# A change to a kernel

A Trainium2 kernel in Tile. Each change is traced through the code before it is run; then its result is given, and at the end why.

## The inputs

From the reference program:

~~~python
D_MODEL = 1024
BATCH = 1
SEQ = 1024
DEPTH = 2
N_MIXERS = 2
A_HEADS = 8
A_HEAD_DIM = 128
A_WIDTH = A_HEADS * A_HEAD_DIM
A_KV_LATENT = 256
IDX_HEADS = 8
IDX_DIM = 64
TOPK_MAX = 256
Q_BLOCK = 128
A_IN_COLS = A_WIDTH + A_KV_LATENT + IDX_HEADS * IDX_DIM + IDX_DIM + IDX_HEADS + A_WIDTH
B_HEADS = 4
B_WIDTH = 2 * D_MODEL
B_V_DIM = B_WIDTH // B_HEADS
B_QK_DIM = B_V_DIM // 2
B_QK_COLS = 2 * B_HEADS * B_QK_DIM
CONV_WIDTH = 4
CHUNK = 64
B_IN_COLS = B_QK_COLS + B_WIDTH + 2 * B_HEADS + B_WIDTH + B_WIDTH
N_A_LAYERS = (DEPTH + 1) // 2
N_B_LAYERS = DEPTH // 2
DEEPNORM_ALPHA = (2 * DEPTH) ** 0.25
DEEPNORM_BETA = (8 * DEPTH) ** -0.25
NORM_EPS = 1e-5
kernel_name = "dsa_mlstm_interleaved_deepnorm"
_drawn_inputs = setup_inputs
def setup_inputs(seed: int = 0) -> dict:
    key = jax.random.key(seed)
    ks = jax.random.split(key, 20)
    f32 = jnp.float32
    def nrm(k, shape, scale):
        return jax.random.normal(k, shape, f32) * scale
    nA, nB = N_A_LAYERS, N_B_LAYERS
    return {
        "x": nrm(ks[0], (BATCH, SEQ, D_MODEL), 1.0),
        "a_w_in": nrm(ks[1], (nA, D_MODEL, A_IN_COLS), D_MODEL ** -0.5),
        "a_kv_norm_g": 1.0 + nrm(ks[2], (nA, A_KV_LATENT), 0.02),
        "a_w_uk": nrm(ks[3], (nA, A_HEADS, A_HEAD_DIM, A_KV_LATENT), A_KV_LATENT ** -0.5),
        "a_w_uv": nrm(ks[4], (nA, A_HEADS, A_KV_LATENT, A_HEAD_DIM), A_KV_LATENT ** -0.5),
        "a_w_out": nrm(ks[5], (nA, A_WIDTH, D_MODEL), A_WIDTH ** -0.5 * DEEPNORM_BETA),
        "a_ln_g": 1.0 + nrm(ks[6], (nA, D_MODEL), 0.02),
        "a_ln_b": nrm(ks[7], (nA, D_MODEL), 0.02),
        "b_w_in": nrm(ks[8], (nB, D_MODEL, B_IN_COLS), D_MODEL ** -0.5),
        "b_i_bias": nrm(ks[9], (nB, B_HEADS), 0.1),
        "b_f_bias": jnp.linspace(3.0, 6.0, B_HEADS, dtype=f32)[None, :] + nrm(ks[10], (nB, B_HEADS), 0.1),
        "b_conv_w": nrm(ks[11], (nB, CONV_WIDTH, B_QK_COLS), CONV_WIDTH ** -0.5),
        "b_conv_b": nrm(ks[12], (nB, B_QK_COLS), 0.02),
        "b_head_norm_g": 1.0 + nrm(ks[13], (nB, B_HEADS, B_V_DIM), 0.02),
        "b_w_out": nrm(ks[14], (nB, B_WIDTH, D_MODEL), B_WIDTH ** -0.5 * DEEPNORM_BETA),
        "b_ln_g": 1.0 + nrm(ks[15], (nB, D_MODEL), 0.02),
        "b_ln_b": nrm(ks[16], (nB, D_MODEL), 0.02),
    }
def setup_inputs(seed=0):
    import zlib
    import numpy as np
    out = dict(_drawn_inputs(seed))
    spreads = {}
    factors = {'a_kv_norm_g': 8.0,
     'a_ln_g': 2.698,
     'b_i_bias': 200.0,
     'b_conv_b': 47.271,
     'b_head_norm_g': 85.546,
     'b_ln_g': 23.449,
     'b_ln_b': 23.425,
     'a_ln_b': 3.792}
    for name, (base, spread) in spreads.items():
        noise = np.random.default_rng([zlib.crc32(name.encode()), seed]).standard_normal(out[name].shape)
        drawn = base * np.exp(spread * noise) if base else spread * noise
        out[name] = __import__('jax').numpy.asarray(drawn.astype(out[name].dtype))
    for name, factor in factors.items():
        out[name] = (out[name] * factor).astype(out[name].dtype)
    return out
~~~

## The kernel

This version passes the check below. Parts that the changes do not touch are left out, as marked.

~~~python
from contextlib import ExitStack
import numpy as np
import concourse.bacc as bacc
import concourse.bass as bass
import concourse.tile as tile
from concourse import mybir
from concourse._compat import with_exitstack
from concourse.masks import make_identity
F32 = mybir.dt.float32
F32R = mybir.dt.float32r
BF16 = mybir.dt.bfloat16
I32 = mybir.dt.int32
AF = mybir.ActivationFunctionType
OP = mybir.AluOpType
T, D = 1024, 1024
NB = 8
EPS = 1e-5
ALPHA = float(4 ** 0.25)
KTOP = 256
A_H, A_HD, A_C = 8, 128, 256
I_H, I_D = 8, 64
B_H, B_QK, B_V = 4, 256, 512
BIG = 1e30
FILL = -1e38
@with_exitstack
def trunk(ctx, tc, I, out):
    nc = tc.nc
    PE, DVE, ACT, POOL, SP = nc.tensor, nc.vector, nc.scalar, nc.gpsimd, nc.sync
    consts = ctx.enter_context(tc.tile_pool(name="consts", bufs=1))
    dram = ctx.enter_context(tc.tile_pool(name="dram", bufs=1, space=bass.MemoryType.DRAM))
    ps = ctx.enter_context(tc.tile_pool(name="ps", bufs=1, space=bass.MemoryType.PSUM))
    xp = ctx.enter_context(tc.tile_pool(name="xp", bufs=16))
    wctx = ExitStack()
    wp = wctx.enter_context(tc.tile_pool(name="wp", bufs=3))
    def ps_a(name="pa"):
        return ps.tile([128, 512], F32, name=name, tag="a", bufs=4)
    def ps_y(name="py"):
        return ps.tile([128, 2, 512], F32, name=name, tag="y", bufs=2)
    def slab(name, dt=F32, shape=(128, 1024)):
        return xp.tile(list(shape), dt, name=name, tag="x", bufs=16)
    def f32(ap):
        return ap.bitcast(F32)
    def split_sb(src, h, l, eng=None):
        ACT.activation(h, src, AF.Copy)
        (eng or DVE).tensor_tensor(l, src, f32(h), op=OP.subtract)
    def mm3(o, sh, sl, mh, ml, start, stop):
        PE.matmul(o, lhsT=sh, rhs=mh, start=start, stop=False)
        PE.matmul(o, lhsT=sh, rhs=ml, start=False, stop=False)
        PE.matmul(o, lhsT=sl, rhs=mh, start=False, stop=stop)
    def load_w(src, shape, pool_l=False):
        st = wp.tile(list(shape), F32, name="w_st", tag="st", bufs=2)
        h = wp.tile(list(shape), F32R, name="w_h", tag="wh", bufs=3)
        l = wp.tile(list(shape), F32R, name="w_l", tag="wl", bufs=3)
        SP.dma_start(st[:], src)
        ACT.activation(h[:], st[:], AF.Copy)
        (POOL if pool_l else DVE).tensor_tensor(l[:], st[:], f32(h[:]), op=OP.subtract)
        return h, l
    ident = consts.tile([128, 128], F32, name="ident")
    make_identity(nc, ident)
    def rsqrt(x, n, pool, pre):
        t = pool.tile([128, n], I32, name=pre + "t", tag=pre + "t", bufs=2)
        y = pool.tile([128, n], F32, name=pre + "y", tag=pre + "y", bufs=2)
        u = pool.tile([128, n], F32, name=pre + "u", tag=pre + "u", bufs=2)
        DVE.tensor_scalar(t[:], x.bitcast(I32), 1, None, op0=OP.logical_shift_right)
        DVE.tensor_scalar(y[:].bitcast(I32), t[:], -1.0, 1597463007.0, op0=OP.mult, op1=OP.add)
        for i in range(3):
            DVE.tensor_tensor(u[:], y[:], y[:], op=OP.mult)
            DVE.scalar_tensor_tensor(u[:], u[:], -0.5, x, op0=OP.mult, op1=OP.mult)
            DVE.scalar_tensor_tensor(y[:], u[:], 1.5, y[:], op0=OP.add, op1=OP.mult)
        return y
    def rsqrt_act(x, pool, pre):
        y = pool.tile([128, 1], F32, name=pre + "y", tag=pre + "y", bufs=2)
        u = pool.tile([128, 1], F32, name=pre + "u", tag=pre + "u", bufs=2)
        ACT.activation(u[:], x, AF.Sqrt)
        DVE.reciprocal(y[:], u[:])
        DVE.tensor_tensor(u[:], y[:], y[:], op=OP.mult)
        DVE.scalar_tensor_tensor(u[:], u[:], -0.5, x, op0=OP.mult, op1=OP.mult)
        DVE.scalar_tensor_tensor(y[:], u[:], 1.5, y[:], op0=OP.add, op1=OP.mult)
        return y
    qctx = ExitStack()
    qp = qctx.enter_context(tc.tile_pool(name="qp", bufs=8, side="right"))
    actx = ExitStack()
    ap_ = actx.enter_context(tc.tile_pool(name="ap", bufs=1))
    z_dram = dram.tile([A_H, 128, 1024], F32, name="z_dram")
    xh_dram = dram.tile([NB, 128, 1024], F32, name="xh_dram")
    kv_g = consts.tile([128, 2], F32, name="kv_g")
# ... lines 87 to 90 left out
    def acc_view(c, hf, m):
        return yq[c][:m, hf, :] if c < 2 else aq[c - 2][hf][:m, :]
    zero = ap_.tile([128, 512], BF16, name="zero", tag="z", bufs=2)
# ... lines 94 to 96 left out
    for k in range(8):
        xs = ap_.tile([128, 1024], F32, name="xs", tag="p", bufs=4)
        st = wp.tile([128, 456], F32, name="w_st", tag="st", bufs=2)
        wh = wp.tile([128, 456], F32R, name="w_h", tag="wh", bufs=3)
        wl = wp.tile([128, 456], F32R, name="w_l", tag="wl", bufs=3)
# ... lines 102 to 117 left out
    def proj_T(src, pool_l=False):
        wh, wl = load_w(src, [128, 8, 128], pool_l)
        y = ps_y()
        for k in range(8):
            for hf in range(2):
                s = slice(hf * 512, hf * 512 + 512)
                mm3(y[:, hf, :], wh[:, k, :], wl[:, k, :], xh[k][:, s], xl[k][:, s], k == 0, k == 7)
        return y[:].rearrange("p a b -> p (a b)")
    qs = [qp.tile([128, 1024], F32R, name="qs", tag="q", bufs=8) for _ in range(8)]
    def stack_q(j, parts):
        for odd in range(2):
            q = qs[2 * j + odd]
            hp = slice(64, 128) if odd else slice(0, 64)
            lp = slice(0, 64) if odd else slice(64, 128)
            for src, t0, n in parts:
                o = slice(t0, t0 + n)
                ACT.activation(q[hp, o], src[hp], AF.Copy)
                DVE.tensor_tensor(q[lp, o], src[hp], f32(q[hp, o]), op=OP.subtract)
    KH = ap_.tile([128, 1024], F32R, name="KH", tag="c", bufs=4)
    KL = ap_.tile([128, 1024], F32R, name="KL", tag="c", bufs=4)
    wrow = ap_.tile([128, 1024], F32, name="wrow", tag="p", bufs=4)
# ... lines 139 to 152 left out
    wcol = consts.tile([128, 8, 8], F32, name="wcol")
# ... lines 154 to 157 left out
    nd = ap_.tile([128, 1024], F32, name="nd", tag="p", bufs=4)
    POOL.iota(nd[:], pattern=[[1, 1024]], base=-896, channel_multiplier=-1,
              allow_small_or_imprecise_dtypes=True)
    M = [ap_.tile([128, 128 * (b + 1)], F32, name=f"M{b}", tag=f"M{b}") for b in range(NB)]
# ... lines 162 to 166 left out
    def scores(b):
        n = 128 * (b + 1)
        nch = 1 if n <= 512 else 2
        w = n // nch
        for ch in range(nch):
            o = slice(ch * w, ch * w + w)
            for h in range(8):
                a = ps_a("sc")
                q = qs[h][:, b * 128:b * 128 + 128]
                PE.matmul(a[:, :w], lhsT=q, rhs=KH[:, o], start=True, stop=False)
                PE.matmul(a[:, :w], lhsT=q, rhs=KL[:, o], start=False, stop=True)
                if h % 2 == 0:
                    r2 = ap_.tile([128, 2, 512], F32, name="r", tag="z", bufs=2)
                r = r2[:, h % 2, :]
                ACT.activation(r[:, :w], a[:, :w], AF.Relu)
                if h == 0:
                    DVE.tensor_scalar(M[b][:, o], r[:, :w], wcol[:, b, h:h + 1], None, op0=OP.mult)
                else:
                    DVE.scalar_tensor_tensor(M[b][:, o], r[:, :w], wcol[:, b, h:h + 1], M[b][:, o],
                                             op0=OP.mult, op1=OP.add)
        POOL.affine_select(M[b][:, n - 128:n], M[b][:, n - 128:n], pattern=[[-1, 128]],
                           compare_op=OP.is_ge, fill=FILL, base=0, channel_multiplier=1)
    def z_unit(h):
        y = proj_T(I["w_z"][h], True)
        z = ap_.tile([128, 1024], F32, name="zs", tag="p", bufs=4)
        ACT.activation(z[:], y, AF.Silu)
        SP.dma_start(z_dram[h], z[:])
    sel_state = {}
    def sel_init(g, blocks, on_act):
        n = len(blocks)
        cand = ap_.tile([128, n], I32, name=f"cand{g}", tag=f"cand{g}")
        cnt = ap_.tile([128, n], F32, name=f"cnt{g}", tag=f"cnt{g}")
        t = ap_.tile([128, n], I32, name=f"selt{g}", tag=f"selt{g}")
        junk = ap_.tile([128, 1024], BF16, name="junk", tag="tl" if on_act else "th", bufs=4)
        POOL.memset(junk[:, 0:1], 0.0)
        DVE.memset(cand[:], 0)
        sel_state[g] = (blocks, on_act, cand, cnt, t, junk)
    def sel_step(g, bit):
        blocks, on_act, cand, cnt, t, junk = sel_state[g]
        for i, b in enumerate(blocks):
            j = junk[:, :128 * (b + 1)]
            if on_act:
# ... lines 209 to 227 left out
    def wide():
        return ap_.tile([128, 1024], F32, name="wide", tag="z", bufs=2)
    def sel_final(g):
# ... lines 231 to 233 left out
        gt = ap_.tile([128, n], F32, name=f"gt{g}", tag=f"cnt{g}")
        def count(thr, op):
            for i, b in enumerate(blocks):
                DVE.tensor_scalar(junk[:, :128 * (b + 1)], M[b][:], thr[:, i:i + 1], None,
                                  op0=op, op1=OP.add, accum_out=gt[:, i:i + 1])
        if on_act:
            nx = ap_.tile([128, n], F32, name=f"nx{g}", tag=f"nx{g}")
            pr = ap_.tile([128, n], I32, name=f"pr{g}", tag=f"pr{g}")
# ... lines 242 to 248 left out
        need = ap_.tile([128, n], F32, name=f"need{g}", tag=f"selt{g}")
        DVE.tensor_scalar(need[:], gt[:], -1.0, float(KTOP), op0=OP.mult, op1=OP.add)
        for i, b in enumerate(blocks):
            w = 128 * (b + 1)
            eq, pf = (wide()[:, :w] for _ in range(2))
# ... lines 254 to 261 left out
    ckss = ap_.tile([128, 8], F32, name="ckss", tag="ckss")
    def ckv_a():
        w = [load_w(I["w_ckv"][i], [128, 4, 256], True) for i in range(2)]
        for tp in range(4):
            if tp % 2 == 0:
                ckf.append(ap_.tile([128, 4, 256], F32, name="ckf", tag="z", bufs=2))
# ... lines 268 to 279 left out
    def ckv_b():
        nonlocal ckh, ckl
        ckh = [ap_.tile([128, 1024], F32R, name="ckh", tag="c", bufs=4) for _ in range(2)]
        ckl = [ap_.tile([128, 1024], F32R, name="ckl", tag="c", bufs=4) for _ in range(2)]
# ... lines 284 to 301 left out
    def q_unit(h):
        y = proj_T(I["w_q"][h], True)
        q[h] = qp.tile([128, 1024], F32, name="qf", tag="q", bufs=8)
        ACT.activation(q[h][:], y, AF.Copy, scale=float(A_HD ** -0.5 * 2.0 ** (h + 1)))
    kT, V, Vf, uw = {}, {}, {}, {}
    def load_u(p):
        uw[p] = load_w(I["w_ukv"][p], [128, 2, 2, 256])
# ... lines 309 to 322 left out
    def v_piece(p, i):
# ... lines 324 to 329 left out
        if i == 0:
            Vf[p] = ap_.tile([128, 4, 256], F32, name="vf", tag="z", bufs=2)
# ... lines 332 to 343 left out
    def q_split(h, eng=POOL):
        qh, ql = slab("qh", F32R), slab("ql", F32R)
        split_sb(q[h][:], qh[:], ql[:], eng)
        qsp[h] = (qh, ql)
    og = [None] * 8
    def z_load(h):
        og[h] = qp.tile([128, 1024], F32, name="og", tag="q", bufs=8)
        SP.dma_start(og[h][:], z_dram[h])
    PR = {}
    pcnt = []
    def soft(h, g):
# ... lines 355 to 357 left out
        P = []
        for b in (2 * g, 2 * g + 1):
# ... lines 360 to 370 left out
            if i < 4:
                p = ap_.tile([128, 1024], F32, name="p", tag="p", bufs=4)
            else:
                p = wp.tile([128, 1024], F32, name="p", tag=("wh", "wl")[i - 4], bufs=3)
            pv = p[:, :n].rearrange("p (a b) -> p a b", a=nch)
            mx = ap_.tile([128, 1], F32, name="mx", tag="mx", bufs=4)
            sm = ap_.tile([128, 1], F32, name="sm", tag="sm", bufs=4)
# ... lines 378 to 386 left out
    def attend(h, g):
        P = PR.pop((h, g))
# ... lines 389 to 391 left out
        for jp in range(g + 1):
# ... lines 393 to 401 left out
            th = ap_.tile([128, 512], F32R, name="pth", tag="th", bufs=4)
            tl = ap_.tile([128, 512], F32R, name="ptl", tag="tl", bufs=4)
# ... lines 404 to 406 left out
            if last:
                pf = ap_.tile([128, 128], F32, name="pf", tag="pf", bufs=3)
# ... lines 409 to 419 left out
        DVE.tensor_tensor(og[h][:, t], o[:, :256], og[h][:, t], op=OP.mult)
    for i, b in enumerate((7, 4, 3, 6, 2, 5)):
        scores(b)
        z_unit(i)
# ... lines 424 to 453 left out
    soft(*steps[1])
    for i, (h, g) in enumerate(steps):
        if i + 2 < len(steps):
            soft(*steps[i + 2])
# ... lines 458 to 462 left out
    x2p = x2ctx.enter_context(tc.tile_pool(name="x2p", bufs=16))
    lctx = ExitStack()
    lp = lctx.enter_context(tc.tile_pool(name="lp", bufs=1))
    lnA = consts.tile([128, 2, 8], F32, name="lnA")
    SP.dma_start(lnA[:], I["a_lnT"])
    W = []
    for k in range(8):
        st = wp.tile([128, 1024], F32, name="w_st", tag="st", bufs=2)
# ... lines 471 to 475 left out
    def x2tile(name, dt=F32R):
        return x2p.tile([128, 4, 512], dt, name=name, tag="x2", bufs=8)
    X1 = [[(x2tile("x1h"), x2tile("x1l")) for _ in range(2)] for _ in range(2)]
    x1 = [[tuple(v[:, k % 4, :] for v in X1[k // 4][i]) for i in range(2)] for k in range(8)]
    def ln_stats(r, pool, pre):
        st = pool.tile([128, 2, 6], F32, name=pre + "st", tag=pre + "st", bufs=2)
        mv = pool.tile([128, 2], F32, name=pre + "mv", tag=pre + "mv", bufs=2)
        for i in range(2):
            DVE.bn_stats(st[:, i, :], r[:, i * 512:i * 512 + 512])
        DVE.bn_aggr(mv[:], st[:].rearrange("p a b -> p (a b)"))
        DVE.tensor_scalar(mv[:, 1:2], mv[:, 1:2], EPS, None, op0=OP.add)
        return mv, rsqrt_act(mv[:, 1:2], pool, pre + "r")
    for b in range(NB):
        t = slice(b * 128, b * 128 + 128)
        xr = lp.tile([128, 1024], F32, name="xr", tag="xr", bufs=1)
        SP.dma_start(xr[:], I["x"][t, :])
        oh = wp.tile([128, 8, 128], F32R, name="oh", tag="wh", bufs=3)
        ol = wp.tile([128, 8, 128], F32R, name="ol", tag="wl", bufs=3)
# ... lines 494 to 500 left out
        r = lp.tile([128, 1024], F32, name="r", tag="r", bufs=2)
# ... lines 502 to 522 left out
    vb = vctx.enter_context(tc.tile_pool(name="vb", bufs=1, side="right"))
    bp = bctx.enter_context(tc.tile_pool(name="bp", bufs=1, side="right"))
    X_dram = dram.tile([B_H, NB, 128, 2312], F32, name="X_dram")
    qk_dram = dram.tile([B_H, 128, 4, 1024], F32, name="qk_dram")
    G_dram = dram.tile([B_H, NB, 128, 4, 128], F32, name="G_dram")
    D_dram = dram.tile([B_H, 128, 1024], F32, name="D_dram")
    row_dram = dram.tile([2, B_H, 1024], F32, name="row_dram")
    r_dram = dram.tile([NB, 128, 1024], F32, name="r_dram")
    dec_dram = dram.tile([2, B_H, NB], F32, name="dec_dram")
    conv_w = consts.tile([128, 16, 4], F32, name="conv_w")
    SP.dma_start(conv_w[:], I["conv_w"])
    conv_b = consts.tile([128, 16], F32, name="conv_b")
    SP.dma_start(conv_b[:], I["conv_b"])
    hn_g = consts.tile([128, 16], F32, name="hn_g")
    SP.dma_start(hn_g[:], I["hn_g"])
    bias = consts.tile([36, 1], F32, name="bias")
    SP.dma_start(bias[:], I["if_bias"])
    one_zero = consts.tile([128, 4], F32, name="one_zero")
    POOL.memset(one_zero[:, 0:1], 1.0)
    POOL.memset(one_zero[:, 1:4], 0.0)
    acol = consts.tile([128, NB, B_H], F32, name="acol")
    emcol = consts.tile([128, NB, B_H], F32, name="emcol")
    wscol = consts.tile([128, B_H, NB], F32, name="wscol")
    dec = consts.tile([128, B_H, NB], F32, name="dec")
    GC, GV = [], []
    def gates():
# ... lines 549 to 551 left out
        li = bp.tile([4, 1024], F32, name="li", tag="li")
        small = consts.tile([4, 2 * NB], F32, name="small")
        for i in range(2):
            ACT.activation(li[:, i * 512:i * 512 + 512], y[i][0:4], AF.Identity, bias=bias[0:4, 0:1])
        R = [bp.tile([36, 1024], F32, name=f"f{i}", tag=f"f{i}") for i in range(5)]
        F = [r[32:36, :] for r in R]
# ... lines 558 to 597 left out
    def gate_cols():
        li, m = GV
        a = ps_a("gt")
        for i, src in enumerate((li, m)):
            for c in range(NB):
                PE.transpose(a[:, (i * 8 + c) * 4:(i * 8 + c) * 4 + 4], src[:, c * 128:c * 128 + 128],
# ... lines 604 to 611 left out
    def gate_tables():
        for h in range(B_H):
            Ab = ci_tile("Ab", F32)
            SP.dma_start(Ab[:], row_dram[0, h].partition_broadcast(128))
            Av = Ab[:].rearrange("p (c t) -> p c t", c=NB)
            POOL.affine_select(Av, Av, pattern=[[0, NB], [1, 128]], compare_op=OP.is_ge, fill=BIG, base=0,
                               channel_multiplier=-1)
            for c in range(NB):
                ACT.activation(Av[:, c, :], Av[:, c, :], AF.Exp, scale=-1.0, bias=acol[:, c, h:h + 1])
            SP.dma_start(D_dram[h], Ab[:])
    XH, XL, XK, XP, XN = 512, 1412, 516, 772, 900
    VE = [(vb.tile([128, 2, 258], F32R, name=f"vh{i}", tag=f"vh{i}"),
           vb.tile([128, 2, 258], F32R, name=f"vl{i}", tag=f"vl{i}")) for i in range(2)]
# ... lines 625 to 628 left out
    def v_unit(c0, c1, on_slabs):
# ... lines 630 to 633 left out
        for i in range(8 // g):
            st = wp.tile([128, g, n], F32, name="v_st", tag="st", bufs=2)
            SP.dma_start(st[:], I["w_vg"][:, g * i:g * i + g, c0:c1])
            if i < 3 and not on_slabs:
                wh = wp.tile([128, g, n], F32R, name="v_h", tag="wh", bufs=3)
                wl = wp.tile([128, g, n], F32R, name="v_l", tag="wl", bufs=3)
# ... lines 640 to 645 left out
        if nv < n:
            G = slab("G", F32, (128, NB, 36))
# ... lines 648 to 671 left out
    TT = {}
    XT = []
    def right_factors(j):
        b1 = bp.tile([128, 2, 512], F32, name="b1", tag="b1")
        b2 = bp.tile([128, 2, 512], F32, name="b2", tag="b2")
# ... lines 677 to 680 left out
        f = bp.tile([128, 2, 512], F32, name="tf", tag="tf")
# ... lines 682 to 694 left out
    def v_unit7(h):
        A = {n: (4 * (i % 2), (h + i // 2) * 512) for i, n in enumerate(("A11", "A12", "A21", "A22"))}
        u, u3 = x2tile("u", F32), x2tile("u3", F32)
        def load(n, j, t=None):
            k, c = A[n]
            if t is None:
                t = wp.tile([128, 2, 512], F32, name="f_st", tag="st", bufs=2)
            SP.dma_start(t[:], I["w_vg"][:, k + 2 * j:k + 2 * j + 2, c:c + 512])
            return t
        S1, S2 = ([load(n, j, vs.tile([128, 2, 512], F32, name=s, tag=s, bufs=2)) for j in range(2)]
                  for s, n in (("S1", "A21"), ("S2", "A11")))
        def factor(j, right):
# ... lines 707 to 716 left out
            wh = wp.tile([128, 2, 512], F32R, name="f_h", tag="wh", bufs=3)
            wl = wp.tile([128, 2, 512], F32R, name="f_l", tag="wl", bufs=3)
            split_sb(t[:], wh[:], wl[:])
            return wh, wl
        def put(i, tb, a, p):
            c = sa.tile([128, 512], F32, name="c", tag="u", bufs=3)
            DVE.tensor_tensor(c[:], a, p, op=OP.add)
            vh, vl = VE[tb % 2]
            cv = c[:].rearrange("p (j n) -> p j n", j=2)
            ACT.activation(vh[:, :, 0:256], cv, AF.Copy)
            DVE.tensor_tensor(vl[:, :, 0:256], cv, f32(vh[:, :, 0:256]), op=OP.subtract)
            for o, v in ((XH, vh), (XL, vl)):
                SP.dma_start(X_dram[h + i, tb, :, o:o + XK], f32(v[:].rearrange("p j n -> p (j n)")))
        def p1(tb, p):
            ACT.activation(u[:, tb], p, AF.Copy)
        def p2(tb, p):
            put(0, tb, u[:, tb], p)
        def p6(tb, p):
            DVE.tensor_tensor(u[:, tb], u[:, tb], p, op=OP.add)
        def p7(tb, p):
            DVE.tensor_tensor(u3[:, tb], u[:, tb], p, op=OP.add)
        def p4(tb, p):
            put(1, tb, u3[:, tb], p)
        def p5(tb, p):
            put(1, 4 + tb, u3[:, tb], p)
            DVE.tensor_tensor(u[:, tb], u[:, tb], p, op=OP.add)
        def p3(tb, p):
            put(0, 4 + tb, u[:, tb], p)
        for n, (right, done) in enumerate((("B11", p1), ("B21", p2), ("T2", p6), ("T3", p7), ("T4", p4),
                                           ("T1", p5), ("B22", p3))):
            if n % 2:
# ... lines 748 to 760 left out
    class Pair:
        def __init__(self, src, i, n, out, post):
            self.src, self.i, self.n, self.out, self.post = src, i, n, out, post
            self.spare = []
        def prep0(self):
            S = [128, 2, 512]
            s1, s2 = (wp.tile(S, F32, name="p_st", tag="st", bufs=2) for _ in range(2))
            for s, i in ((s1, self.i), (s2, self.i + 1)):
                SP.dma_start(s[:].rearrange("p a b -> p (a b)"), self.src[i].rearrange("p k c -> p (k c)"))
            self.s, self.L = (s1, s2), {}
            self.group(s1[:], "A11", "A12")
        def group(self, src, a, b):
            S = [128, 2, 512]
            g = (wp.tile(S, F32R, name="p_h", tag="wh", bufs=3),
                 wp.tile(S, F32R, name="p_l", tag="wl", bufs=3))
            split_sb(src, g[0][:], g[1][:])
            self.L[a], self.L[b] = (g, 0), (g, 1)
        def prep1(self):
            s1, s2 = self.s
            f = self.f = sa.tile([128, 3, 512], F32, name="p_f", tag="pf")
            DVE.tensor_tensor(f[:, 1], s2[:, 0], s2[:, 1], op=OP.add)
            DVE.tensor_tensor(f[:, 0], f[:, 1], s1[:, 0], op=OP.subtract)
            self.group(f[:, 0:2], "S2", "S1")
            DVE.tensor_tensor(s2[:, 0], s1[:, 0], s2[:, 0], op=OP.subtract)
            DVE.tensor_tensor(f[:, 2], s1[:, 1], f[:, 0], op=OP.subtract)
        def prep2(self):
            self.group(self.s[1][:], "S3", "A22")
        def prep3(self):
            g3 = (sa.tile([128, 512], F32R, name="p_h3", tag="h3"),
                  sa.tile([128, 512], F32R, name="p_l3", tag="l3"))
            split_sb(self.f[:, 2], g3[0][:], g3[1][:])
            self.L["S4"] = (g3, None)
        def product(self, o, left, right):
            g, e = self.L[left]
            h, l = ((x[:] if e is None else x[:, e]) for x in g)
            for k in range(4):
                c = slice(k * 128, k * 128 + 128)
                mm3(o, h[:, c], l[:, c], *TT[right, k], k == 0, k == 3)
            return o
        def plus(self, u, p):
            t = self.tile("u", 3)
            DVE.tensor_tensor(t, u, p, op=OP.add)
            return t
        def tile(self, tag, bufs):
            if self.spare:
                return self.spare.pop(0)
            return sa.tile([128, 512], F32, name=tag, tag=tag, bufs=bufs)[:]
        def last(self, between):
            R = [row_tile("u") for _ in range(2)]
            self.spare = [R[0][:, 0:512], R[0][:, 512:1024], R[1][:, 0:512]] + 4 * [R[1][:, 512:1024]]
            self.s1()
            self.s6()
            self.s5()
            between(0)
            self.u3 = self.plus(self.u2, self.product(ps_a("p7")[:], "S3", "T3"))
            self.out(1, 1, self.u3, self.y[:, 0])
            self.s4()
            between(1)
            self.s2()
            between(2)
            self.s3(False)
        def s1(self):
            p = self.product(ps_a("p1")[:], "A11", "B11")
            self.u1 = self.tile("u", 3)
            ACT.activation(self.u1, p, AF.Copy)
        def s2(self):
            self.out(0, 0, self.u1, self.product(ps_a("p2")[:], "A12", "B21"))
        def s6(self):
            self.u2 = self.plus(self.u1, self.product(ps_a("p6")[:], "S2", "T2"))
        def s5(self):
            self.y = ps_y("ys")
            self.product(self.y[:, 0], "S1", "T1")
        def s7(self):
            self.u3 = self.plus(self.u2, self.product(ps_a("p7")[:], "S3", "T3"))
            self.out(1, 1, self.u3, self.y[:, 0])
        def s4(self):
            self.out(1, 0, self.u3, self.product(ps_a("p4")[:], "A22", "T4"))
        def s3(self, post=True):
            u = self.u2
            DVE.tensor_tensor(u, u, self.product(self.y[:, 1], "S4", "B22"), op=OP.add)
            self.out(0, 1, u, self.y[:, 0])
            if post:
                self.post()
    def row_tile(name):
        return sp.tile([128, 1024], F32, name=name, tag="y", bufs=5)
    SG = {}
    def o_pair(h, i, n):
        t = SG[h, i] = []
        def out(r, c, a, p):
            if not t:
                t.extend([row_tile("sg"), row_tile("sg")])
            d = t[r][:, c * 512:c * 512 + 512]
            DVE.tensor_tensor(d, a, p, op=OP.add)
            ACT.activation(d, d, AF.Sigmoid)
        return Pair(I["w_o"], 4 * h + 2 * i, n, out, lambda: None)
    def z_pair(h, i, n):
        def out(r, c, a, p):
            t = SG[h, i]
            vt = 2 * i + r
            d = t[r][:, c * 512:c * 512 + 512]
            z = pair.tile("z", 1)
            DVE.tensor_tensor(z, a, p, op=OP.add)
            ACT.activation(z, z, AF.Silu)
            DVE.scalar_tensor_tensor(d, z, hn_g[:, 4 * h + vt:4 * h + vt + 1], d,
                                     op0=OP.mult, op1=OP.mult)
        def post():
            for r, t in enumerate(SG.pop((h, i))):
                SP.dma_start(G_dram[h][:, :, 2 * i + r, :].rearrange("c p t -> p c t"),
                             t[:].rearrange("p (c t) -> p c t", c=NB))
        pair = Pair(I["w_z1"], 4 * h + 2 * i, n, out, post)
        return pair
    def qk_pair(h, i, n):
        t = []
        def out(r, c, a, p):
            if not t:
                t.extend([row_tile("yq"), row_tile("yq")])
            DVE.tensor_tensor(t[r][:, c * 512:c * 512 + 512], a, p, op=OP.add)
        def post():
            for r, y in enumerate(t):
                w = 4 * h + 2 * i + r
                acc = row_tile("acc")
                ACT.activation(acc[:], y[:], AF.Identity, scale=conv_w[:, w, 3:4], bias=conv_b[:, w:w + 1])
                for j in range(1, 4):
                    DVE.scalar_tensor_tensor(acc[:, j:], y[:, 0:1024 - j], conv_w[:, w, 3 - j:4 - j],
                                             acc[:, j:], op0=OP.mult, op1=OP.add)
                ACT.activation(acc[:], acc[:], AF.Silu)
                SP.dma_start(qk_dram[h][:, 2 * i + r, :], acc[:])
        return Pair(I["w_qk"], 4 * h + 2 * i, n, out, post)
    class ChunkInputs:
        def __init__(self, h, g):
            self.h, self.g = h, g
        def load(self):
            h, o = self.h, slice(self.g * 512, self.g * 512 + 512)
            qk, e = x2tile("cqk", F32), x2tile("ce", F32)
            self.qk = [qk[:, i, :] for i in range(4)]
            self.Dt, self.gb, self.ph, self.pl = (e[:, i, :] for i in range(4))
            SP.dma_start(qk[:, 2:4, :], qk_dram[h][:, 2:4, o])
            SP.dma_start(qk[:, 0:2, :], qk_dram[h][:, 0:2, o])
            SP.dma_start(self.Dt, D_dram[h][:, o])
            SP.dma_start(self.gb, row_dram[1, h, o].partition_broadcast(128))
        def put(self, o, n, c0, nc_, t):
            SP.dma_start(X_dram[self.h][c0:c0 + nc_, :, o:o + n].rearrange("c p t -> p c t"),
                         f32(t).rearrange("p (c t) -> p c t", c=nc_))
        def scores(self):
            qk, c0 = self.qk, 4 * self.g
            a = ps_a("ms")
            for c in range(4):
                s = slice(c * 128, c * 128 + 128)
                PE.matmul(a[:, s], lhsT=qk[2][:, s], rhs=qk[0][:, s], start=True, stop=False)
                PE.matmul(a[:, s], lhsT=qk[3][:, s], rhs=qk[1][:, s], start=False, stop=True)
            p = self.Dt
            DVE.scalar_tensor_tensor(p, a[:], 1.0 / 16, p, op0=OP.mult, op1=OP.mult)
            ph, pl = self.ph.bitcast(F32R), self.pl.bitcast(F32R)
            split_sb(p, ph, pl)
            self.put(XH + XP, 128, c0, 4, ph)
            self.put(XL + XP, 128, c0, 4, pl)
            for i in range(2):
                DVE.scalar_tensor_tensor(qk[i], qk[i], 1.0 / 16, self.gb, op0=OP.mult, op1=OP.mult)
                q = ci_tile("qhl", F32R)
                split_sb(qk[i], q[:, 0:512], q[:, 512:1024])
                self.put(128 * i, 128, c0, 4, q[:, 0:512])
                self.put(256 + 128 * i, 128, c0, 4, q[:, 512:1024])
        def keys(self, g):
            kt = ps_a("kt")
            c0 = 4 * self.g + 2 * g
            for c in range(2):
                t = slice((2 * g + c) * 128, (2 * g + c) * 128 + 128)
                for i in range(2):
                    PE.transpose(kt[:, c * 256 + i * 128:c * 256 + i * 128 + 128], self.qk[2 + i][:, t],
                                 ident[:])
            kk = ci_tile("kk", F32R)
            for c in range(2):
                w = wscol[:, self.h, c0 + c:c0 + c + 1]
                s, hs, ls = (slice(o + c * 256, o + c * 256 + 256) for o in (0, 0, 512))
                ACT.activation(kk[:, hs], kt[:, s], AF.Copy, scale=w)
                DVE.scalar_tensor_tensor(kk[:, ls], kt[:, s], w, f32(kk[:, hs]), op0=OP.mult, op1=OP.subtract)
            self.put(XH + XK, 256, c0, 2, kk[:, 0:512])
            self.put(XL + XK, 256, c0, 2, kk[:, 512:1024])
    def load_w2(k, st, h, l):
        SP.dma_start(st[:], I["b_w_out"][k])
        split_sb(st[:], h[:], l[:])
        return h, l
    W2 = {}
    v_unit(1792, 2056, False)
    gates()
    gate_cols()
    v_unit(1024, 1536, True)
    XT += [slab("T", F32R, (128, 2, 512)) for _ in range(8)]
    right_factors(2)
    right_factors(3)
    right_factors(0)
    right_factors(1)
    v_unit(1536, 1792, False)
    bctx.close()
    actx, sctx = ExitStack(), ExitStack()
    sa = actx.enter_context(tc.tile_pool(name="sa", bufs=1))
    vs = vctx.enter_context(tc.tile_pool(name="vs", bufs=1, side="right"))
    v_unit7(0)
    vctx.close()
    sp = sctx.enter_context(tc.tile_pool(name="sp", bufs=1, side="right"))
    def ci_tile(name, dt):
        return sp.tile([128, 1024], dt, name=name, tag="ci", bufs=2)
    order = ctx.enter_context(ExitStack())
    order.enter_context(tc.manual_schedule(engines={PE.engine}))
    qk = [(qk_pair, h, i) for h in range(B_H) for i in range(2)]
    oz = [[(f, h, i) for f in (o_pair, z_pair)] for h in range(B_H) for i in range(2)]
    todo = qk[:3] + oz[0] + qk[3:5] + oz[1] + qk[5:7] + oz[2] + qk[7:] + sum(oz[3:], [])
    pairs = [f(h, i, n) for n, (f, h, i) in enumerate(todo)]
    units = {n: ChunkInputs(u // 2, u % 2) for u, n in enumerate((3, 4, 7, 8, 11, 12, 15, 17))}
    staged = {}
    def w2_stage(k, st):
        staged[k] = st
        SP.dma_start(st, I["b_w_out"][k])
    def w2_split(k):
        W2[k] = slab("wo2", F32R), slab("wo2", F32R)
        split_sb(staged.pop(k), *(v[:] for v in W2[k]))
    p = pairs[0]
    for f in (p.prep0, p.prep1, p.prep2, p.prep3, p.s1, p.s2):
        f()
    for n, p in enumerate(pairs[:-1]):
        q = pairs[n + 1]
        u = units.get(n)
        if n + 1 in units:
            units[n + 1].load()
        if n == 19:
            for k in (0, 2):
                st = x2tile("w2_st", F32)
                for i in range(2):
                    w2_stage(k + i, st[:, 2 * i:2 * i + 2, :].rearrange("p a b -> p (a b)"))
            for k in (4, 5):
                w2_stage(k, ci_tile("w2_st", F32)[:])
        q.prep0()
        p.s6()
        p.s5()
        q.prep1()
        p.s7()
        if n == 1:
            gate_tables()
        if u:
            u.scores()
        if q != pairs[-1]:
            q.s1()
        if u:
            u.keys(0)
        p.s4()
        q.prep2()
        if q != pairs[-1]:
            q.s2()
        if u:
            u.keys(1)
        p.s3()
        q.prep3()
    ST, IN = {}, {}
    def views(q, hi, lo, G):
        qs = [q[:, i * 128:i * 128 + 128] for i in range(4)] if q is not None else None
        k = [v[:, XK + i * 128:XK + i * 128 + 128] for v in (hi, lo) for i in range(2)]
        p = [v[:, XP:XP + 128] for v in (hi, lo)]
        vh, vl = (v[:, 0:XK].rearrange("p (j n) -> p j n", j=2) for v in (hi, lo))
        return qs, k, p, vh, vl, G
    order.close()
    seam = ctx.enter_context(ExitStack())
    seam.enter_context(tc.manual_schedule(engines={e.engine for e in (PE, ACT, DVE, SP)}))
    X0 = {}
    def between(i):
        if i == 0:
            for h in range(2):
                X0[h] = slab("X0", F32R), slab("X0", F32R)
                for v, o in zip(X0[h], (XH, XL)):
                    SP.dma_start(f32(v[:, 0:XN]), X_dram[h, 0, :, o:o + XN])
        if i < 2:
            w2_split(2 * i)
            w2_split(2 * i + 1)
    w2_stage(6, row_tile("w2_st")[:])
    pairs[-1].last(between)
    actx.close()
    x2ctx.close()
    wctx.close()
    mp = ctx.enter_context(tc.tile_pool(name="mp", bufs=1))
    def m_load(h, c):
        if (h, c) in ((0, 0), (1, 0)):
            q, v = None, X0[h]
        else:
            X = mp.tile([128, XL + XN], F32R, name="X", tag="X", bufs=3)
            o = 0 if c else XH
            SP.dma_start(f32(X[:, o:]), X_dram[h, c][:, o:])
            q, v = X[:, 0:XH], (X[:, XH:XH + XN], X[:, XL:XL + XN])
        G = mp.tile([128, 512], F32, name="sG", tag="sG", bufs=4)
        SP.dma_start(G[:], G_dram[h, c].rearrange("p v t -> p (v t)"))
        IN[h, c] = views(q, *v, G)
    def next_loads(s):
        if s + 1 < len(steps):
            hp1, c1 = steps[s + 1]
            for h in (2 * hp1, 2 * hp1 + 1):
                m_load(h, c1)
    steps = [(hp, c) for hp in range(2) for c in range(NB)]
    next_loads(0)
    pairs[-1].post()
    next_loads(-1)
    lnt = [mp.tile([128, 1024], F32, name=n, tag=n) for n in ("ga", "ba")]
    def lnt_load():
        for t_, n in zip(lnt, ("a_ln_g", "a_ln_b")):
            SP.dma_start(t_[:], I[n].partition_broadcast(128))
            DVE.tensor_scalar(t_[:], t_[:], ALPHA, None, op0=OP.mult)
    def s4(name):
        return mp.tile([128, 1024], F32, name=name, tag="s4", bufs=3)
    def w2m():
        return ep.tile([128, 1024], F32R, name="wo2", tag="w2", bufs=8)
    def m_num(h, c, hr, ss):
        q, _, p, vh, vl, _ = IN[h, c]
        e = h % 2
        num = ps_y("num")
        for j in range(2):
            mm3(num[:, j, :258], *p, vh[:, j, :], vl[:, j, :], True, c == 0)
        if c:
            Cf, Ch, Cl = ST[h]
            for j in range(2):
                for i in range(2):
                    mm3(num[:, j, :258], q[i], q[2 + i], Ch[:, i, j, :], Cl[:, i, j, :], False, i == 1)
        ACT.activation(hr[:, e, :, :], num[:, :, :258], AF.Copy)
        ACT.activation(num[:, :, :256], num[:, :, :256], AF.Square, accum_out=ss[:, e:e + 1])
    def m_update(h, c):
        _, k, _, vh, vl, _ = IN[h, c]
        if c == NB - 1:
            return
        if c == 0:
            ST[h] = (mp.tile([128, 2, 2, 258], F32, name="Cf", tag="Cf", bufs=2),
                     mp.tile([128, 2, 2, 258], F32R, name="Ch", tag="Ch", bufs=2),
                     mp.tile([128, 2, 2, 258], F32R, name="Cl", tag="Cl", bufs=2))
        Cf, Ch, Cl = ST[h]
        dc = dec[:, h, c:c + 1]
        for i in range(2):
            u = ps_y("up")
            for j in range(2):
                mm3(u[:, j, :258], k[i], k[2 + i], vh[:, j, :], vl[:, j, :], True, True)
            if c == 0:
                ACT.activation(Cf[:, i], u[:, :, :258], AF.Copy)
            else:
                DVE.scalar_tensor_tensor(Cf[:, i], Cf[:, i], dc, u[:, :, :258], op0=OP.mult, op1=OP.add)
            split_sb(Cf[:, i], Ch[:, i], Cl[:, i])
    def m_den(hp, c, hr, ss):
        den = mp.tile([128, 2], F32, name="den", tag="den", bufs=2)
        dn = hr[:, :, 0, 256]
        DVE.tensor_tensor(den[:], dn, emcol[:, c, 2 * hp:2 * hp + 2], op=OP.max)
        DVE.scalar_tensor_tensor(den[:], dn, -1.0, den[:], op0=OP.mult, op1=OP.max)
        DVE.scalar_tensor_tensor(den[:], den[:], EPS * B_V, den[:], op0=OP.mult, op1=OP.mult)
        DVE.tensor_tensor(den[:], den[:], ss[:], op=OP.add)
        DVE.tensor_scalar(den[:], den[:], 1.0 / B_V, None, op0=OP.mult)
        rs = rsqrt(den[:], 2, mp, "mr")
        for e in range(2):
            ACT.activation(hr[:, e, :, 0:256], hr[:, e, :, 0:256], AF.Copy, scale=rs[:, e:e + 1])
    def m_tail(h, c, hr):
        G = IN.pop((h, c))[5]
        e = h % 2
        at = ps_a("hT")
        for vt in range(4):
            PE.transpose(at[:, vt * 128:vt * 128 + 128],
                         hr[:, e, vt // 2, (vt % 2) * 128:(vt % 2) * 128 + 128], ident[:])
        hT = mp.tile([128, 512], F32, name="hT", tag="hT", bufs=1)
        DVE.tensor_tensor(hT[:], at[:], G[:], op=OP.mult)
        oh = mp.tile([128, 512], F32R, name="oh", tag="oh", bufs=2)
        ol = mp.tile([128, 512], F32R, name="ol", tag="ol", bufs=2)
        split_sb(hT[:], oh[:], ol[:])
        return oh, ol
    def out_mm(y, s, hp, O, ks):
        for k in ks:
            oh, ol = O[k // 4]
            c = slice((k % 4) * 128, (k % 4) * 128 + 128)
            w = W2[8 * hp + k]
            mm3(y[:, :s.stop - s.start], oh[:, c], ol[:, c], w[0][:, s], w[1][:, s], k == 0, k == 7)
    class Out:
        def __init__(self, hp, b, O):
            self.hp, self.b, self.O = hp, b, O
            cuts = (0, 512, 768, 1024) if hp and b == NB - 1 else (0, 512, 1024)
            self.parts = [slice(cuts[i], cuts[i + 1]) for i in range(len(cuts) - 1)]
            self.r = s4("r")
            SP.dma_start(self.r[:], (r_dram if hp else xh_dram)[b])
            if not hp:
                for t_, op in zip(lnt, (OP.mult, OP.add)):
                    DVE.tensor_tensor(self.r[:], self.r[:], t_[:], op=op)
            else:
                self.st = mp.tile([128, 4, 6], F32, name="fst", tag="fst", bufs=2)
            self.y = {}
        def mm(self, i, ks):
            if i not in self.y:
                self.y[i] = ps_a("yo")
            out_mm(self.y[i], self.parts[i], self.hp, self.O, ks)
            if ks[-1] == 7:
                s, r = self.parts[i], self.r
                DVE.tensor_tensor(r[:, s], r[:, s], self.y[i][:, :s.stop - s.start], op=OP.add)
                if self.hp:
                    for j in range(s.start // 256, s.stop // 256):
                        DVE.bn_stats(self.st[:, j, :], r[:, j * 256:j * 256 + 256])
        def end(self):
            b, r = self.b, self.r
            if not self.hp:
                SP.dma_start(r_dram[b], r[:])
                return
            mv = mp.tile([128, 2], F32, name="fmv", tag="fmv", bufs=2)
            DVE.bn_aggr(mv[:], self.st[:].rearrange("p a b -> p (a b)"))
            DVE.tensor_scalar(mv[:, 1:2], mv[:, 1:2], EPS, None, op0=OP.add)
            rs = rsqrt_act(mv[:, 1:2], mp, "fr")
            for s in self.parts:
                DVE.scalar_tensor_tensor(r[:, s], r[:, s], mv[:, 0:1], lnc[0][:, s], op0=OP.subtract,
                                         op1=OP.mult)
            for s in self.parts:
                DVE.scalar_tensor_tensor(r[:, s], r[:, s], rs[:, 0:1], lnc[1][:, s], op0=OP.mult, op1=OP.add)
                SP.dma_start(out[b * 128:b * 128 + 128, s], r[:, s])
    lnc = []
    prev = None
    K8 = list(range(8))
    for s, (hp, c) in enumerate(steps):
        A, Bh = 2 * hp, 2 * hp + 1
        hr = mp.tile([128, 2, 2, 258], F32, name="hr", tag="hr", bufs=2)
        ss = mp.tile([128, 2], F32, name="mss", tag="mss", bufs=2)
        m_num(A, c, hr, ss)
        m_num(Bh, c, hr, ss)
        late = s == NB + 1
        if prev and not late:
            prev.mm(0, K8)
        if s == 0:
            for k in (4, 5):
                w2_split(k)
        m_update(A, c)
        if prev and not late:
            prev.mm(1, K8[:4])
        m_update(Bh, c)
        if s:
            next_loads(s)
        else:
            w2_split(6)
            sctx.close()
            ep = ctx.enter_context(tc.tile_pool(name="ep", bufs=1, side="right"))
            w2_stage(7, s4("w2_st")[:])
        m_den(hp, c, hr, ss)
        if prev:
            if late:
                prev.mm(0, K8)
# ... lines 1198 to 1200 left out
        O = [m_tail(h, c, hr) for h in (A, Bh)]
# ... lines 1202 to 1209 left out
        if s == NB:
            for k in range(12, 16):
                W2[k] = load_w2(k, s4("w2_st"), slab("wo2", F32R), slab("wo2", F32R))
            for n, tg in (("b_ln_g", "ga"), ("b_ln_b", "ba")):
                t_ = mp.tile([128, 1024], F32, name=n, tag=tg)
# ... lines 1215 to 1230 left out
    def colT(m):
        n = m.shape[1] // 128
        return c(m.reshape(8, 128, n, 128).transpose(2, 1, 0, 3))
# ... lines 1234 to 1244 left out
    def perm(m):
        n = m.shape[0]
        return m.reshape(n, 2, 4, 256).transpose(0, 2, 1, 3).reshape(n, 2048)
# ... lines 1248 to 1260 left out
def kernel(**inputs):
# ... lines 1262 to 1264 left out
    for name, a in pack(inputs).items():
        arrays[f"in_{name}_dram"] = a
        I[name] = nc.dram_tensor(f"in_{name}_dram", a.shape, mybir.dt.from_np(a.dtype),
                                 kind="ExternalInput").ap()
    out = nc.dram_tensor("out_0_dram", (1, T, D), F32, kind="ExternalOutput").ap()
# ... lines 1270 to 1274 left out
~~~

## The check

Each version is built for the chip and then run in the instruction-level simulator with its race detector on. The run must end, and the outputs must be finite and agree with the reference within bounds. A version can fail by a data race, a semaphore race, a deadlock, NaN or inf, wrong values, a read of memory that it has not written, or a refusal by the build. The simulator fills memory that was never written with NaN and refuses most reads of bytes that still belong to an earlier tile. Tile gives a tile its slot at its first write; tiles of one tag take their slots in the order in which the code first writes them, while other ready work may be reordered; a deadlock over slots is found when the kernel is built.

## Change 1, to the kernel above

~~~diff
--- before.py
+++ after.py
@@ -964,9 +964,9 @@
     order.enter_context(tc.manual_schedule(engines={PE.engine}))
     qk = [(qk_pair, h, i) for h in range(B_H) for i in range(2)]
     oz = [[(f, h, i) for f in (o_pair, z_pair)] for h in range(B_H) for i in range(2)]
-    todo = qk[:3] + oz[0] + qk[3:5] + oz[1] + qk[5:7] + oz[2] + qk[7:] + sum(oz[3:], [])
+    todo = qk[:2] + oz[0] + qk[2:4] + oz[1] + qk[4:6] + oz[2] + qk[6:] + sum(oz[3:], [])
     pairs = [f(h, i, n) for n, (f, h, i) in enumerate(todo)]
-    units = {n: ChunkInputs(u // 2, u % 2) for u, n in enumerate((3, 4, 7, 8, 11, 12, 15, 17))}
+    units = {n: ChunkInputs(u // 2, u % 2) for u, n in enumerate((3, 4, 7, 8, 11, 12, 15, 16))}
     staged = {}
     def w2_stage(k, st):
         staged[k] = st
~~~

### Trace

1. The diff has two hunks, both data tables.
   - `todo`: the slices become `qk[:2]`, `qk[2:4]`, `qk[4:6]`, `qk[6:]`. This moves pairs between trips and touches row tag "y" (5 slots), `SG`, `qk_dram` and `G_dram`.
   - `units`: the last key goes from 17 to 16. This moves the load and compute of `ChunkInputs(3, 1)`, touching tags "x2", "ci", PSUM tag "a" and `X_dram`.

2. Is every pair still present exactly once?
   - Old order: 0 qk00, 1 qk01, 2 qk10, 3 o00, 4 z00, 5 qk11, 6 qk20, 7 o01, 8 z01, 9 qk21, 10 qk30, 11 o10, 12 z10, 13 qk31, 14 o11, and so on.
   - New order: 0 qk00, 1 qk01, 2 o00, 3 z00, 4 qk10, 5 qk11, 6 o01, 7 z01, 8 qk20, 9 qk21, 10 o10, 11 z10, 12 qk30, 13 qk31, 14 o11, 15 z11, 16 o20, up to 23 z31.
   - Both hold 8 + 16 = 24 pairs, and entries 13 to 23 are identical. `pairs[-1]` is still z31, so `last`, `between` and `n == 19` meet the same objects.

3. Does a unit load `qk_dram[h]` before both of its pairs have stored it? The store is in `post`, called from `p.s3()`; the load is `units[n + 1].load()` at the top of trip n.
   - h=0: the second pair is 1, and the load opens trip 2.
   - h=1: pair 5, load in trip 6.
   - h=2: pair 9, load in trip 10.
   - h=3: pair 13, loads in trips 14 and now 15.
   
   Each store precedes its load in program order through the same DRAM tile, so the dependency is recorded. The Trainium skill's DMA page says issue order alone does not order such DMAs; here the wait comes from the tracked write and read of `qk_dram`.

4. `D_dram` is written by `gate_tables()` at `n == 1`, and the first `SP.dma_start(self.Dt, D_dram[h][:, o])` is in trip 2. The columns it needs were made before the loop. This order is unaltered.

5. Can the five "y" slots run short? `q.s2()` allocates rows through `out(0, 0, ...)` before `p.s3()` posts.
   - Trip 0 (qk00 to qk01): 2 yq + 1 yq + 2 acc = 5; qk01's second row, first written in `p.s7()` of trip 1, can take the slot of `t[0]`, whose reads end in the first turn of `post`.
   - Trip 1 (qk01 to o00): 2 yq + 1 sg + 2 acc = 5, the same release.
   - Trip 2 (o00 to z00): only the 2 sg; z uses `pair.tile("z", 1)`.
   - Trip 3 (z00 to qk10): 2 sg + 1 yq = 3.
   - Trip 4 is qk to qk, and trip 5 is qk to o. Trip 13 (qk31 to o11) is again 5; trip 15 (z11 to o20) is 3.
   
   The accumulator rows of earlier trips depend only on their own stores. No trip needs a sixth simultaneous row.

6. Does any z pair see an empty `SG[h, i]`? `z_pair.out` indexes `t[r]`. Each o directly precedes its z, and o's `out(0, 0)` in trip n-1 extends the list before z's `out` in trip n. The write to each quarter by z follows o's Sigmoid on that quarter: (0,0) by o.s2 before z.s2; (0,1) by o.s3 before z.s3. `SG.pop` comes at z's post.

7. Units 15 and 16 are now adjacent. `units[16].load()` runs at the top of trip 15, before unit 15's `scores` and `keys`. Can it overwrite live data or lock up?
   - A load takes two fresh "x2" tiles. If no slot is free, its first write waits for unit 15's tiles, last read by `keys(1)` and the ph/pl `put` DMAs.
   - Nothing in trip 15's PE work before `keys(1)` reads unit 16's tiles, so the wait has no cycle. Only PE is in `manual_schedule`; the SP loads for `q.prep0()` are free to be scheduled ahead.
   - Unit 16's first use is `u.scores()` in trip 16.

8. Do units beside qk pairs contend for "a" or "ci"? In trip 4, p=qk10 with unit 4: the bank users in order are p6, p7, ms, q's p1, kt, p4, q's p2, kt. Each consumer depends on earlier PE work and on `Dt`, "u", ci and row slots; rows fit by step 5. "ci" takes qhl, qhl, kk, kk, each freed by its `put`. So no later PE instruction is needed to free an earlier bank.

9. At trip 19 the two `x2tile("w2_st")` and two `ci_tile` come after unit 16 rather than 17, so there is more slack. `X_dram[3]` for g=1 is written one trip earlier, ahead of every `m_load`; its columns and chunks (4 to 7) are unchanged.

10. Weighing: which factors keep the other x2 tiles alive lies in `right_factors`, partly left out, but the unit loads need only two slots at a time. No fault was found. The riskiest new access is unit 16's load behind unit 15, closed by the per-tile slot wait and the `keys(1)` order in step 7. The forecast is a pass, with a slot deadlock as the remaining risk.

Verdict before the run: it passes the check (chance of passing: 89 in 100).

### Result

The version passed the check. It also gave the right result on a Trainium2 chip.

## Why change 1 passed

A near version produced NaN or inf:

~~~text
NonfiniteError: qk_dram_6296 has 131072 nan elements, 100%
~~~

From that version to this one:

~~~diff
--- before.py
+++ after.py
@@ -965,8 +965,7 @@
     qk = [(qk_pair, h, i) for h in range(B_H) for i in range(2)]
     oz = [[(f, h, i) for f in (o_pair, z_pair)] for h in range(B_H) for i in range(2)]
-    todo = (qk[:2] + oz[0] + qk[2:4] + oz[1] + qk[4:5] + oz[2] + qk[5:6] + oz[3] + qk[6:]
-            + sum(oz[4:], []))
+    todo = qk[:2] + oz[0] + qk[2:4] + oz[1] + qk[4:6] + oz[2] + qk[6:] + sum(oz[3:], [])
     pairs = [f(h, i, n) for n, (f, h, i) in enumerate(todo)]
-    units = {n: ChunkInputs(u // 2, u % 2) for u, n in enumerate((2, 3, 6, 7, 12, 13, 16, 17))}
+    units = {n: ChunkInputs(u // 2, u % 2) for u, n in enumerate((3, 4, 7, 8, 11, 12, 15, 16))}
     staged = {}
     def w2_stage(k, st):
@@ -996,5 +995,5 @@
         q.prep1()
         p.s7()
-        if n == 0:
+        if n == 1:
             gate_tables()
         if u:
~~~

The easiest place to break is the distance between a head's second qk pair and its first unit. Trip n runs `units[n + 1].load()` at its top, while `post` stores `qk_dram` from `p.s3()` near the trip's end. A first-unit key must therefore exceed the index of that pair by at least two. This rule comes from the code.

With the new `todo`, the second qk pairs stand at 1, 5, 9 and 13. `enumerate((3, 4, 7, 8, 11, 12, 15, 16))` places the first loads in trips 2, 6, 10 and 14, each one trip after the store.

In the near version the second pairs stand at 1, 5, 11 and 15, but the first keys are 2, 6, 12 and 16. The loads then fall in trips 1, 5, 11 and 15, ahead of the store in the same trip. The first is `SP.dma_start(qk[:, 2:4, :], qk_dram[h][:, 2:4, o])` in trip 1, and it covers 128 × 2 × 512 = 131072 elements. The message gives exactly that count, all NaN, on `qk_dram`: these rows had not been written. A dependency on a store can be tracked only if the store comes earlier in the code.

The trace in hindsight. The forecast was right. Step 3 decided it: its pair indices 1, 5, 9, 13 and load trips 2, 6, 10, 14, 15 recount correctly. Step 1 is false in "two hunks": the diff prints one hunk with two changed lines. Step 10's "the unit loads need only two slots at a time" agrees with step 7: unit 16's tiles are first read in trip 16, so their load can wait for unit 15's two slots. Step 4's claim that the needed columns were made before the loop rests on left-out lines of `gates` and `gate_cols`, and step 10's remark on other x2 tiles on `right_factors`. The pass settles the slot deadlock that step 10 left open for this version.

To carry over. When pipeline stages are reordered by index tables, work out for each consumer the trip in which its prefetch is issued, not the trip in which it computes, and check that the producer's store is written earlier in the code.
